# A change to a kernel

A Trainium2 kernel in raw Bass. Each change is traced through the code before it is run; then its result is given, and at the end why.

## The inputs

From the reference program:

~~~python
D_MODEL = 1024
BATCH = 1
SEQ = 1024
DEPTH = 1
D_FF = 2816
POOL_WIDTH = D_MODEL // 2
POOL_WINDOWS = (2, 4, 8, 16)
N_POOL_GROUPS = len(POOL_WINDOWS)
POOL_GROUP = POOL_WIDTH // N_POOL_GROUPS
N_SB_HEADS = 8
SB_HEAD_DIM = 64
SB_WIDTH = N_SB_HEADS * SB_HEAD_DIM
Q_BLOCK = 128
IN_WIDTH = POOL_WIDTH + 3 * SB_WIDTH + 2 * D_MODEL
RMS_EPS = 1e-6
kernel_name = "macaron_pool_stickbreaking_gated_hybrid"
_drawn_inputs = setup_inputs
def setup_inputs(seed: int = 0) -> dict:
    key = jax.random.key(seed)
    ks = jax.random.split(key, 20)
    f32 = jnp.float32
    def w(k, shape, fan_in):
        return jax.random.normal(k, shape, f32) * (fan_in ** -0.5)
    def gain(k, shape):
        return 1.0 + 0.05 * jax.random.normal(k, shape, f32)
    L = DEPTH
    return {
        "x": jax.random.normal(ks[0], (BATCH, SEQ, D_MODEL), f32),
        "ffn1_norm": gain(ks[1], (L, D_MODEL)),
        "ffn1_w_gate_up": w(ks[2], (L, D_MODEL, 2 * D_FF), D_MODEL),
        "ffn1_w_down": w(ks[3], (L, D_FF, D_MODEL), D_FF),
        "mix_norm": gain(ks[4], (L, D_MODEL)),
        "w_in": w(ks[5], (L, D_MODEL, IN_WIDTH), D_MODEL),
        "pool_w_group": w(ks[6], (L, N_POOL_GROUPS, POOL_GROUP, POOL_GROUP), POOL_GROUP),
        "pool_scale": gain(ks[7], (L, POOL_WIDTH)),
        "w_branch_pool": w(ks[8], (L, POOL_WIDTH, D_MODEL), POOL_WIDTH),
        "w_branch_attn": w(ks[9], (L, SB_WIDTH, D_MODEL), SB_WIDTH),
        "w_out": w(ks[10], (L, D_MODEL, D_MODEL), D_MODEL),
        "ffn2_norm": gain(ks[11], (L, D_MODEL)),
        "ffn2_w_gate_up": w(ks[12], (L, D_MODEL, 2 * D_FF), D_MODEL),
        "ffn2_w_down": w(ks[13], (L, D_FF, D_MODEL), D_FF),
        "final_norm": gain(ks[14], (D_MODEL,)),
    }
def setup_inputs(seed=0):
    import zlib
    import numpy as np
    out = dict(_drawn_inputs(seed))
    spreads = {}
    factors = {'pool_scale': 2.817, 'ffn2_norm': 3.247}
    for name, (base, spread) in spreads.items():
        noise = np.random.default_rng([zlib.crc32(name.encode()), seed]).standard_normal(out[name].shape)
        drawn = base * np.exp(spread * noise) if base else spread * noise
        out[name] = __import__('jax').numpy.asarray(drawn.astype(out[name].dtype))
    for name, factor in factors.items():
        out[name] = (out[name] * factor).astype(out[name].dtype)
    return out
~~~

## The kernel

This version passes the check below. Parts that the changes do not touch are left out, as marked.

~~~python
from contextlib import ExitStack
import concourse.bass as bass
from concourse import mybir
P = 128
SEQ, DM, DFF = 1024, 1024, 2816
PW, SBW, HD = 512, 512, 64
WINDOWS = (2, 4, 8, 16)
EPS = 1e-6
KT = DM // P
NT = SEQ // P
HALF = SEQ // 2
FT = DFF // P
PAIRS = FT // 2
BR = PW // P
QSCALE = float(HD) ** -0.5
PAD = max(WINDOWS)
# ... lines 17 to 29 left out
KF = FT // 2
# ... lines 31 to 39 left out
DEEP = (KF, KT // 2, KF)
# ... lines 41 to 59 left out
EARLY = 0
GATE_UNITS = tuple(((0, j), (0, j + 1)) for j in range(0, EARLY, 2)) + tuple(((0, j), (1, j)) for j in range(EARLY, KT))
# ... lines 62 to 67 left out
    return Q_B - 1 if g == U_V[1] else Q_B + g - U_B
TILE_ORDER = (7, 6, 1, 0, 5, 4, 3, 2)
# ... lines 70 to 80 stand in the diff
    return len(range(slot, before, 3))
def attention_tiles():
    tiles = []
    for pair in PAIR_ORDER:
        for e in range(2):
            for qt in TILE_ORDER:
                width = (qt + 1) * P
                chunks = [(0, width)] if width <= HALF else [(HALF, width), (0, HALF)]
                tiles.append(dict(head=len(tiles) // NT, pair=pair, e=e, qt=qt, width=width, chunks=chunks))
    return tiles
# ... lines 91 to 97 stand in the diff
GATE_PART = 3 * KT
# ... lines 99 to 105 stand in the diff
    shares[1] += 8
    marks, total = [0], 0
# ... lines 108 to 112 left out
GATE_MARKS = gate_marks()
def gate_step(index):
# ... lines 115 to 130 left out
def macaron_layer(nc, x, ffn1_norm, ffn1_w_gate_up, ffn1_w_down, mix_norm, w_in, pool_w_group, pool_scale,
# ... lines 132 to 135 left out
    FB = 4
    ctx = ExitStack()
    with ctx:
        base = (nc.sbuf_base + 31) // 32 * 32
        K = 1024
# ... lines 141 to 157 left out
        hn = at("hn", [P, 4, 2, DM], f32, base + 32 * K)
        xs = at("xs", [P, 4, 2, DM], f32, base + 88 * K)
        wa_lo, wa_raw, wa_hi = [], [], []
        for r, o in enumerate((120, 150)):
            lo, raw = both(f"wa_lo{r}", [P, 8, 4, P], base + o * K)
# ... lines 163 to 194 left out
        def operands(st, e):
            if st == 1:
                lo, raw, hi = out_places[out_at[e]]
                a, kf = DOWN[e // DEEP[1]][0], e % DEEP[1]
                return (lo[:, :], raw[:, :], hi[:, 0, :]), (m_lo[a][:, kf, :], m_of[a][:, kf, :], hi[:, 1, :])
            lo, raw, hi = slot_of(st, e)
# ... lines 201 to 206 left out
        def o_part(u, pair, th, rows=slice(0, P)):
            return u[rows, 2 * pair + th, 0:HALF]
        O_PARTS = [(pair, slice(0, 2)) for pair in PAIR_ORDER[:-1]] + [(PAIR_ORDER[-1], slice(th, th + 1)) for th in (1, 0)]
        def o_piece(u, i):
            pair, ths = O_PARTS[i]
# ... lines 212 to 243 left out
        ws_hi = at("ws_hi", [P, 8, 4, P], f32r, W0)
        ws_lo = at("ws_lo", [P, 8, 4, P], f32r, W0 + 16 * K)
        ws_raw = at("ws_raw", [P, 8, 4, P], f32, R0)
# ... lines 247 to 250 left out
        q_st = at("q_st", [P, 2, SEQ], f32r, o)
        k_hi2 = at("k_hi2", [P, 2, SEQ], f32r, o + 8192)
        k_lo2 = at("k_lo2", [P, 2, SEQ], f32r, o + 16384)
# ... lines 254 to 261 left out
        XP = PAD + SEQ
        xpad = [at(f"xpad{m}", [P, 2, XP], f32, X0 + 7936 + 2 * XP * FB * m) for m in range(2)]
        s_a = at("s_a", [P, XP], f32, o + 2 * XP * FB)
# ... lines 265 to 277 left out
        bank = ctx.enter_context(nc.psum_tensor("bank", [P, 8, HALF], f32))
        h_dram = nc.dram_tensor("h_dram", (NT, P, DM), f32, kind="Internal").ap()
        act_dram = nc.dram_tensor("act_dram", (KF, P, 8, HALF), f32, kind="Internal").ap()
        wo_dram = nc.dram_tensor("wo_dram", (KT // 2, P, 4, HALF), f32, kind="Internal").ap()
        wd_dram = nc.dram_tensor("wd_dram", (KF, P, 4, HALF), f32, kind="Internal").ap()
        qk_dram = nc.dram_tensor("qk_dram", (2, 4, P, 2 * SEQ), f32, kind="Internal").ap()
        v_dram = nc.dram_tensor("v_dram", (2, P, 2 * SEQ), f32, kind="Internal").ap()
        o_dram = nc.dram_tensor("o_dram", (2, BR, P, SEQ), f32, kind="Internal").ap()
        g_dram = nc.dram_tensor("g_dram", (KT, 2, P, 3, HALF), f32, kind="Internal").ap()
        def sem(name):
            return ctx.enter_context(nc.semaphore(name))
# ... lines 289 to 291 left out
        wo_in = [sem(f"wo_in{i}") for i in range(SLOTS)]
        dn_in = [sem(f"dn_in{i}") for i in range(SLOTS)]
# ... lines 294 to 299 stand in the diff
        gt_in = [sem(f"gt_in{i}") for i in range(4)]
# ... lines 301 to 305 left out
        ring_sp = [sem(f"ring_sp{i}") for i in range(3)]
# ... lines 307 to 310 left out
        const_set = sem("const_set")
# ... lines 312 to 335 left out
        mb_hi = sem("mb_hi")
        mb_lo = sem("mb_lo")
        mb_prod = sem("mb_prod")
        mb_copied = sem("mb_copied")
        mb_add = sem("mb_add")
# ... lines 341 to 364 left out
        sum_ok = sem("sum_ok")
# ... lines 366 to 416 left out
        def wd_use(which, kf, out=False):
# ... lines 418 to 430 left out
        def pool_block(w, par, slot, n=1):
            return w[:, par, slot // 4, 2 * (slot % 4):2 * (slot % 4 + n), :]
        def value_rows(w, par, kt, n=1):
            rows = w[:, par].rearrange("p a k f -> p (a k f)")[:, kt * HALF:(kt + n) * HALF]
            return rows.rearrange("p (k n) -> p k n", n=HALF)
# ... lines 436 to 438 left out
            return u[:, 4 * (block_ in (1, 2)):4 * (block_ in (1, 2)) + 4, block_ // 2 * HALF:(block_ // 2 + 1) * HALF]
# ... lines 440 to 446 stand in the diff
                for t in (2 * RING_AT[n], 2 * RING_AT[n] + 1):
# ... lines 448 to 463 stand in the diff
            return v_st[:, t % 4] if t else v_first[:, :]
# ... lines 465 to 467 left out
        def _(sp_):
# ... lines 469 to 482 left out
            def store_act(which, u, pair, r, plain=False):
# ... lines 484 to 487 left out
                sp_.dma_start(act_dram[pair][:, 2 * r:2 * r + 2, :], g[r][:, :, :]).then_inc(act_sp[r], 16)
# ... lines 489 to 511 left out
            def load_dn(which, e):
# ... lines 513 to 524 left out
                if w_src[0] == "w":
                    src = wd_rows[st][:, KF * w_src[1] + kf, w_src[2] * HALF:(w_src[2] + 1) * HALF]
                else:
                    src = wd_dram[kf][:, w_src[1], :]
                sp_.dma_start(w_raw_, src).then_inc(into, 16)
                sp_.dma_start(a_raw_, act_dram[kf][:, a_src, :]).then_inc(into, 16)
            def load_out(e):
# ... lines 532 to 537 left out
                if w_src[0] == "w":
                    src = wd_rows[1][:, DEEP[1] * w_src[1] + kf, w_src[2] * HALF:(w_src[2] + 1) * HALF]
                else:
                    src = wo_dram[kf][:, w_src[1], :]
# ... lines 542 to 732 left out
            def load_head(hn):
                pair, rows = PAIR_ORDER[hn // 2], slice(64 * (hn % 2), 64 * (hn % 2) + 64)
                top, low, slot = slice(0, 64), slice(64, P), hn % 2
                if hn >= 2:
                    sp_.wait_ge(z_ok, CHUNKS[NT * (hn - 1)])
                elif hn:
                    sp_.wait_ge(acc_ready, 4 * Q_GATE)
                else:
# ... lines 741 to 750 stand in the diff
                sp_.wait_ge(pv_ok, NT * (pair + 1))
                sp_.dma_start(v_w[:, pair].rearrange("p t e a c -> p (t e a c)").bitcast(f32), v_dram[pair]).then_inc(v_in[pair], 16)
# ... lines 753 to 771 left out
            def store_gate(fb):
                j, th, ab = GATE_BANKS[fb]
                kind, tile = GATE_UNITS[j][ab]
                if kind == 0:
                    sp_.wait_ge(gated, POOL_FBS.index(fb) + 1)
# ... lines 777 to 781 left out
            def store_o(pn):
                x_ = TILES[2 * pn]
                rows = slice(64 * x_["e"], 64 * x_["e"] + 64)
                cols = slice(x_["qt"] // 2 * 2 * P, (x_["qt"] // 2 + 1) * 2 * P)
                sp_.wait_ge(ohi, pn + 1)
                for part in range(2):
                    sp_.dma_start(o_dram[part, x_["pair"], rows, cols],
                                  ost[64 * part:64 * part + 64, pn % 2, :]).then_inc(o_sp[pn % 2], 16)
            LAST = PAIR_ORDER[-1]
            def load_output(i, rows, cols=slice(0, HALF)):
                pair, ths = O_PARTS[i]
                for part, dst in ((0, o_piece(u_hi, i).bitcast(f32)), (1, o_piece(xu, i))):
                    src = o_dram[part, pair, rows, ths.start * HALF:ths.stop * HALF].rearrange("p (t n) -> p t n", n=HALF)
                    sp_.dma_start(dst[rows, :, cols], src[:, :, cols]).then_inc(o_in[i], 16)
            def move_o(pn, i, cols):
                sp_.wait_ge(ohi, pn + 1)
                for part, dst in ((0, o_piece(u_hi, i).bitcast(f32)), (1, o_piece(xu, i))):
                    sp_.dma_start(dst[64:P, 0, cols], ost[64 * part:64 * part + 64, pn % 2, :]).then_inc(o_in[i], 16)
            for s in range(NA + DRAIN):
                if s % NT == 0 and 2 <= s // NT + 1 < HEADS:
                    load_head(s // NT + 1)
                for pair in range(2):
                    if s == NT * (2 + 2 * pair) + 4:
                        load_v(pair)
# ... lines 806 to 817 stand in the diff
                            sp_.wait_ge(o_sp[b], 32 * (NA // 4 - 2))
                        for i in range(3):
                            load_output(i, slice(0, P))
                        for i in range(3, 5):
                            load_output(i, slice(0, 64))
                    if s == NA:
                        for b in range(2):
                            sp_.wait_ge(o_sp[b], 32 * (NA // 4 - 1))
                            load_output(3 + b, slice(64, P), slice(HALF // 2 * (1 - b), HALF // 2 * (2 - b)))
# ... lines 827 to 840 left out
            sp_.wait_ge(pv_ok, NA // 2)
# ... lines 842 to 867 left out
        def _(pe):
# ... lines 869 to 887 left out
            def plain_part(r, dst, ab, th, cols, by_pass=False):
                for n in range(3 * KT):
                    kt, p = (n % KT, (0, 2, 1)[n // KT]) if by_pass else (n // 3, n % 3)
# ... lines 891 to 932 left out
            def product(i, s, r):
                place, hi, lo, (kind, slot) = PRODUCTS[i]
                dst = bank[:, 4 * s + place, :]
                for n in range(12):
                    kt, p = n // 3, n % 3
# ... lines 938 to 1024 left out
            def products(dst, w_slot, ab, rhs_hi, rhs_lo, part=(0, 3 * KT)):
                last = None
                for m in range(*part):
                    kt, p = m // 3, m % 3
# ... lines 1029 to 1057 left out
            def values(half, tiles):
# ... lines 1059 to 1061 left out
                for t in tiles:
# ... lines 1063 to 1068 left out
                    for n in range(3 * KT // 2):
                        kt, p = n // 3, n % 3
# ... lines 1071 to 1091 left out
            def branch_sum(b, weights, rhs_hi, rhs_lo):
                for n in range(3 * BR):
                    kt, p = n // 3, n % 3
# ... lines 1095 to 1097 left out
            def pool_branch_unit(u):
# ... lines 1099 to 1101 left out
                for i in range(7):
# ... lines 1103 to 1114 left out
                    for n in range(3 * BR // 2):
                        kt, p = n // 3, n % 3
# ... lines 1117 to 1127 left out
            def mix_unit(b):
                s = (b + 1) % 2
                for i in range(7):
                    place, hi, lo, (kind, slot) = PRODUCTS[i]
                    if b == 0 and i == 0:
                        pe.wait_ge(tr_free, 4 * NT)
                    if b == 1 and i in (0, 1, 3, 4):
                        wait_bank(place, Q_A[1] + 1)
                    if b >= 2 and i == 0:
                        pe.wait_ge(mb_copied, 2 * (b - 2) + 2)
# ... lines 1138 to 1144 stand in the diff
                        pe.wait_ge(mb_copied, 2 * b + 1)
                    if i >= 5:
                        pe.wait_ge(mb_add, 5 * b + i - 3)
                    for n in range(12):
                        kt, p = n // 3, n % 3
                        if kind == "b":
# ... lines 1151 to 1157 stand in the diff
                unit_quad(U_A[m], U_A[m] % 2, Q_A[m], fresh=m == 0)
            for b in range(NM):
# ... lines 1160 to 1169 left out
            def gate_parts(first, end):
                for g in range(first, end):
                    fb, m = g // GATE_PART, g % GATE_PART
                    j, th, ab = GATE_BANKS[fb]
                    if m == 0:
                        if fb == GATE_FIRST[j]:
                            pe.wait_ge(whi, U_GATE + j + 1)
                            pe.wait_ge(wlo, U_GATE + j + 1)
                        if fb >= 2:
                            pe.wait_ge(gate_free[fb % 2], fb // 2)
                    cols = slice(th * HALF, (th + 1) * HALF)
                    last = products(bank[:, 4 + fb % 2, :], j % 2, ab, lambda kt: u_hi[:, kt, cols],
                                    lambda kt: u_lo[:, kt, cols], part=(m, m + 1))
                    if m == GATE_PART - 1:
                        last.then_inc(gate_ready, 1)
            def logits(n, part):
# ... lines 1186 to 1192 stand in the diff
                if c == 2:
                    wait_bank(0, Q_GATE)
                if c >= 3:
                    pe.wait_ge(sg_ok, c - 2)
                b, w = (6 + c % 3) % 8, c1 - c0
                nc.tensor.matmul(bank[:, b, 0:w], q_st[:, slot, qs], k_hi2[:, slot, c0:c1], start=True, stop=False,
                                 skip_group_check=True)
                last = nc.tensor.matmul(bank[:, b, 0:w], q_st[:, slot, qs], k_lo2[:, slot, c0:c1], start=False,
                                        stop=True, skip_group_check=True)
                last.then_inc(z_ok, 1)
            def turn(n):
                x_ = TILES[n]
                pe.wait_ge(a_ok, n + 1)
                for part in range(len(x_["chunks"])):
                    tb = CHUNKS[n] + part
                    if tb >= 2:
                        pe.wait_ge(alo, tb - 1)
                    else:
                        wait_bank(1 + tb, Q_GATE)
                    for kb in range(4 * part, min(4 * part + 4, x_["qt"] + 1)):
                        last = nc.tensor.transpose(bank[:, 1 + tb % 2, (kb % 4) * P:(kb % 4 + 1) * P],
                                                   weights_of(n)[:, kb * P:(kb + 1) * P], ident[:, :])
                    last.then_inc(t_ok, 1)
            def weigh(pn):
                x_ = TILES[2 * pn]
                slot, qp = x_["pair"] % 2, x_["qt"] // 2
                pe.wait_ge(alo, CHUNKS[2 * pn + 2])
                if pn:
                    pe.wait_ge(ohi, pn)
                else:
                    wait_bank(3, Q_GATE)
                if x_["pair"] < 2 and pn % NT == 0:
                    pe.wait_ge(v_in[slot], 16)
                for kb in range(2 * qp + 2):
                    c0 = 0 if kb <= 2 * qp else P
                    dst, values = bank[:, 3, c0:2 * P], v_w[:, slot, kb, x_["e"]].rearrange("p a c -> p (a c)")
                    nc.tensor.matmul(dst, values, at_hi[:, kb, c0:], start=kb == 0, stop=False, skip_group_check=True)
                    last = nc.tensor.matmul(dst, values, at_lo[:, kb, c0:], start=False, stop=kb == 2 * qp + 1,
                                            skip_group_check=True)
                last.then_inc(pv_ok, 1)
            for b in range(2):
                wait_bank(b, Q_GATE - 1)
            for s in range(NA + DRAIN):
                g0, g1 = GATE_MARKS[s], GATE_MARKS[s + 1]
# ... lines 1237 to 1256 stand in the diff
                for th in (1, 0) if j == 0 else (0, 1):
                    b = branch_bank(j, th)
# ... lines 1259 to 1263 left out
                    branch_sum(b, lambda w, kt: w[:, par, 0, kt, :],
                               lambda kt: o_part(u_hi, kt, th), lambda kt: o_part(u_lo, kt, th))
            pe.wait_ge(sg_ok, CHUNKS[NA])
            for j in range(KT):
                branch_tile(j, j % 2, j // 2)
            pe.wait_ge(alo, CHUNKS[NA])
            pe.wait_ge(ohi, NA // 2)
# ... lines 1271 to 1274 left out
        def _(act):
# ... lines 1276 to 1362 left out
            def dn_hi_of(st, e):
                lo, raw, hi = operands_flat(st, e)
# ... lines 1365 to 1487 left out
            def mix_hi(b, g):
                if g in (0, 3):
                    act.wait_ge(mb_in, 32 * (b + 1))
# ... lines 1491 to 1500 stand in the diff
                nc.scalar.activation(mix_dst(b, 0, 0), bank[:, 4 * ((b + 1) % 2), :], ACT.Copy).then_inc(mb_copied, 1)
            def mix_second(b):
                act.wait_ge(mb_prod, 7 * b + 3)
                if b:
                    act.wait_ge(mb_add, 5 * b)
                nc.scalar.activation(mid[:, :], bank[:, 4 * ((b + 1) % 2), :], ACT.Copy).then_inc(mb_copied, 1)
            def mix_post(b, a, th, adds):
                kind = MIX_UNITS[b][0]
                if kind == "xp":
                    return
                act.wait_ge(mb_add, 5 * b + adds)
                if kind == "gate":
                    nc.scalar.activation(mix_dst(b, a, th), mix_dst(b, a, th), ACT.Sigmoid).then_inc(mb_post, 1)
                else:
                    nc.scalar.activation(ring_hi[tile_of(b, a) % 3][:, th * HALF:(th + 1) * HALF], mix_dst(b, a, th), ACT.Copy,
# ... lines 1516 to 1528 stand in the diff
                if b + 1 < NM:
                    mix_hi(b + 1, 2)
                mix_post(b, 0, 1, 4)
            def values_hi(half):
                par = U_V[half] % 2
                act.wait_ge(raw_in[par], 32 * (U_V[half] // 2 + 1))
                act.wait_ge(mb_prod, 7 * NM - (0 if half else 3))
                nc.scalar.activation(w_hi[:, par], w_raw[:, par], ACT.Copy).then_inc(whi, 1)
            def take_v(t):
# ... lines 1538 to 1544 stand in the diff
                nc.scalar.activation(v_w[:, :, t, :, 0, :], acc[:, 1], ACT.Copy)
                if t > 4:
                    act.wait_ge(v_sp[b], 16)
                nc.scalar.activation(value_place(t)[:, :, :, 0, :], acc[:, 0], ACT.Copy).then_inc(ev_hi, 1)
            def pool_hi(m, ab):
                act.wait_ge(sum_ok, 2 * m + ab + 1)
                if m == 1:
                    act.wait_ge(acc_ready, G_READY[0] + 3)
                nc.scalar.activation(y_hi[:, ab, :], (s_a if ab else s_b)[:, PAD:], ACT.Copy).then_inc(yhi, 1)
# ... lines 1554 to 1593 left out
                take_first(0, b)
            mix_sums_hi(2, 3)
# ... lines 1596 to 1609 stand in the diff
            values_hi(1)
            pool_hi(0, 0)
            act.wait_ge(pool_in, 48)
            act.wait_ge(mb_add, 5 * NM)
            nc.scalar.activation(wg_hi[:, :, :], wg_raw[:, :, :], ACT.Copy).then_inc(wghi, 1)
            pool_hi(0, 1)
            take_v(0)
            take_v(1)
# ... lines 1618 to 1645 left out
            def betas(n):
                x_ = TILES[n]
# ... lines 1648 to 1661 left out
            def turned_hi(n):
                x_ = TILES[n]
                if n >= 2:
                    act.wait_ge(pv_ok, n // 2)
                for part in range(len(x_["chunks"])):
                    tb, kbs = CHUNKS[n] + part, slice(4 * part, min(4 * part + 4, x_["qt"] + 1))
                    act.wait_ge(t_ok, tb + 1)
                    nb, c0 = kbs.stop - kbs.start, (x_["qt"] % 2) * P
                    nc.scalar.activation(at_hi[:, kbs, c0:c0 + P],
                                         bank[:, 1 + tb % 2, 0:nb * P].rearrange("p (k c) -> p k c", k=nb),
                                         ACT.Copy).then_inc(ahi, 1)
            def take_o(pn):
                act.wait_ge(pv_ok, pn + 1)
                if pn >= 2:
                    act.wait_ge(o_sp[pn % 2], 32 * (pn // 2))
                nc.scalar.activation(ost[:, pn % 2, :], bank[:, 3, 0:2 * P], ACT.Copy).then_inc(ohi, 1)
            def split_piece(j, piece):
# ... lines 1679 to 1685 left out
                ab, kts = 2 * piece // PIECES, slice(KT // 2 * (piece % 2), KT // 2 * (piece % 2 + 1))
                nc.scalar.activation(w_hi[:, par, ab, kts, :], w_raw[:, par, ab, kts, :],
                                     ACT.Copy).then_inc(whi if piece == PIECES - 1 else wpiece, 1)
            def stage_gate(fb):
                act.wait_ge(gate_ready, fb + 1)
                if fb >= 2:
# ... lines 1692 to 1701 stand in the diff
                    continue
                for fb in BANKS_DONE[s]:
# ... lines 1704 to 1728 left out
        def _(dve):
            def flat(ap):
                return ap.rearrange("p a k f -> p (a k f)") if len(ap.shape) == 4 else ap.rearrange("p k f -> p (k f)")
            def low(dst, raw, hi):
                return nc.vector.tensor_tensor(dst, raw, hi.bitcast(f32), ALU.subtract)
# ... lines 1734 to 1748 left out
            def take_lo(k, t):
                n, cols = NT * k + t, slice(t % 4 * P, (t % 4 + 1) * P)
                for j in range(2):
# ... lines 1752 to 1754 left out
                    if k == 1:
                        wide = slice(t * P, (t + 1) * P)
                        dst, hi = u_lo[:, 4 * j:4 * j + 4, wide], u_hi[:, 4 * j:4 * j + 4, wide]
                    else:
                        i = u_block(4 * j, t // 4)
                        dst = lo_b[:, i:i + 4, cols]
                        hi = hi_b12[:, :, cols] if i == 12 else hi_b[:, i:i + 4, cols]
# ... lines 1762 to 1772 left out
            def sums_of_u_lo(which, p):
                dve.wait_ge(t_hi, 4 * which + p + 1)
                dst, raw, hi = (t[:, p].rearrange("p s k c -> p (s k c)") for t in (lo_t, raw_t, hi_t))
# ... lines 1776 to 2040 left out
            def take_v(t):
                hi_taken()
                acc = bank[:, (t + 4) % 8, :].rearrange("p (m s e c) -> p m s e c", m=2, s=2, e=2)
                nc.vector.tensor_tensor(v_w[:, :, t, :, 1, :], acc[:, 1], v_w[:, :, t, :, 0, :].bitcast(f32), ALU.subtract)
                nc.vector.tensor_tensor(value_place(t)[:, :, :, 1, :], acc[:, 0], value_place(t)[:, :, :, 0, :].bitcast(f32),
                                        ALU.subtract).then_inc(acc_free[t % 4], 1)
            def take_group(m):
                for b in range(4):
# ... lines 2049 to 2051 left out
                    nc.vector.scalar_tensor_tensor(
                        out=yp_lo[:, g, cols], in0=bank[:, 4 * m + b, :], scalar=pscale[:, g:g + 1],
                        in1=yp_hi[:, yp_block(g), cols].bitcast(f32), op0=ALU.mult, op1=ALU.subtract).then_inc(acc_free[b], 1)
# ... lines 2055 to 2068 left out
            def mix_sums_lo(n, slot):
                dve.wait_ge(rt_sum, 4)
                dve.wait_ge(rt_hi, n)
                low(tu_lo[:, slot], tu_raw[:, slot], tu_hi[:, slot]).then_inc(rt_lo, 1)
            def mix_weight_sums(b):
                a11, a12, s2, s1, s3, s4, a21, a22 = (ws_raw[:, s].rearrange("p k f -> p (k f)") for s in range(8))
                dve.wait_ge(mb_in, 32 * (b + 1))
                nc.vector.tensor_tensor(s1, a21, a22, ALU.add).then_inc(mb_sum, 1)
                dve.wait_ge(mb_sum, 4 * b + 1)
                nc.vector.tensor_tensor(s2, s1, a11, ALU.subtract).then_inc(mb_sum, 1)
                nc.vector.tensor_tensor(s3, a11, a21, ALU.subtract).then_inc(mb_sum, 1)
# ... lines 2080 to 2087 stand in the diff
                dst = mix_dst(b, 0, 0)
                nc.vector.tensor_tensor(dst, bank[:, 4 * ((b + 1) % 2) + 1, :], dst, ALU.add).then_inc(mb_add, 1)
            def mix_c22(b, part):
                dst, s = mix_dst(b, 1, 1), (b + 1) % 2
                if part:
                    dve.wait_ge(mb_prod, 7 * b + 5)
# ... lines 2094 to 2100 stand in the diff
                    nc.vector.tensor_tensor(dst, bank[:, 4 * s + 2, :], mid[:, :], ALU.add).then_inc(mb_add, 1)
            def mix_c12(b):
                dve.wait_ge(mb_prod, 7 * b + 6)
                nc.vector.tensor_tensor(mix_dst(b, 0, 1), bank[:, 4 * ((b + 1) % 2) + 2, :], mid[:, :], ALU.add).then_inc(mb_add, 1)
            def mix_c21(b):
                dve.wait_ge(mb_prod, 7 * b + 7)
                nc.vector.tensor_tensor(mix_dst(b, 1, 0), bank[:, 4 * ((b + 1) % 2) + 3, :], mid[:, :], ALU.add).then_inc(mb_add, 1)
            def mix_out(b, a, th, posts):
                if MIX_UNITS[b][0] != "qk":
                    return
                dve.wait_ge(mb_post, 4 * b + posts)
                n, cols = tile_of(b, a) % 3, slice(th * HALF, (th + 1) * HALF)
                nc.vector.scalar_tensor_tensor(out=ring_lo[n][:, cols], in0=ring_raw[n][:, cols], scalar=1.0 if a else QSCALE,
                                               in1=ring_hi[n][:, cols].bitcast(f32), op0=ALU.mult, op1=ALU.subtract).then_inc(mb_out, 1)
# ... lines 2115 to 2131 stand in the diff
                    mix_lo(b + 1, 2)
# ... lines 2133 to 2137 left out
                ins.then_inc(chain, 1)
                dve.wait_ge(chain, links[0])
# ... lines 2140 to 2150 stand in the diff
                    src, dst, width = dst[:, :], (s_b if dst is s_a else s_a), 2 * width
# ... lines 2152 to 2158 stand in the diff
                dve.wait_ge(yhi, 2 * m + ab + 1)
                nc.vector.tensor_tensor(y_lo[:, ab, :], (s_a if ab else s_b)[:, PAD:XP], y_hi[:, ab, :].bitcast(f32),
# ... lines 2161 to 2167 left out
            def pool_weight_sums(u):
                par = (U_B + u) % 2
                a11, a12, s2, s1, s3, s4, a21, a22 = (flat(pool_block(w_raw, par, s)) for s in range(8))
                dve.wait_ge(raw_in[par], 32 * ((U_B + u) // 2 + 1))
                nc.vector.tensor_tensor(s1, a21, a22, ALU.add).then_inc(pool_sum, 1)
                dve.wait_ge(pool_sum, 4 * u + 1)
                nc.vector.tensor_tensor(s2, s1, a11, ALU.subtract).then_inc(pool_sum, 1)
                nc.vector.tensor_tensor(s3, a11, a21, ALU.subtract).then_inc(pool_sum, 1)
                dve.wait_ge(pool_sum, 4 * u + 2)
                nc.vector.tensor_tensor(s4, a12, s2, ALU.subtract).then_inc(pool_sum, 1)
# ... lines 2178 to 2194 left out
            def sums_of_y_lo(n, slot):
                dve.wait_ge(rt_hi, 4 + n)
                low(yt_lo[:, slot], yt_raw[:, slot], yt_hi[:, slot]).then_inc(rt_lo, 1)
# ... lines 2198 to 2238 left out
            mix_weight_sums(0)
            mix_sums_lo(1, 2)
# ... lines 2241 to 2254 stand in the diff
            mix_c21(NM - 1)
            pool_tile(0, 0)
# ... lines 2257 to 2262 left out
            take_v(0)
            take_v(1)
# ... lines 2265 to 2267 left out
            take_v(2)
            take_v(3)
# ... lines 2270 to 2283 stand in the diff
                    pool_c11(u)
                split_static(U_B + u + 1)
# ... lines 2286 to 2288 left out
                if u + 2 < KT // 2:
                    pool_weight_sums(u + 2)
# ... lines 2291 to 2294 left out
            def weigh_keys(n):
# ... lines 2296 to 2300 left out
                nc.vector.tensor_tensor_scan(tail_p[:, 0:w][:, ::-1], keep[:, n % 2, 0:w][:, ::-1],
                                             zero_col[:, :].to_broadcast([P, w]), 1.0, ALU.mult, ALU.add).then_inc(scan_ok, 1)
                dve.wait_ge(scan_ok, n + 1)
                b = weights_of(n)[:, 0:w - 1]
                nc.vector.tensor_tensor(b, b, tail_p[:, 1:w], ALU.mult).then_inc(a_ok, 1)
            def turned_lo(n):
                x_ = TILES[n]
                for part in range(len(x_["chunks"])):
                    tb, kbs = CHUNKS[n] + part, slice(4 * part, min(4 * part + 4, x_["qt"] + 1))
                    dve.wait_ge(ahi, tb + 1)
                    nb, c0 = kbs.stop - kbs.start, (x_["qt"] % 2) * P
                    nc.vector.tensor_tensor(at_lo[:, kbs, c0:c0 + P],
                                            bank[:, 1 + tb % 2, 0:nb * P].rearrange("p (k c) -> p k c", k=nb),
                                            at_hi[:, kbs, c0:c0 + P].bitcast(f32), ALU.subtract).then_inc(alo, 1)
            def split_piece(j, piece):
# ... lines 2316 to 2320 left out
                ab, kts = 2 * piece // PIECES, slice(KT // 2 * (piece % 2), KT // 2 * (piece % 2 + 1))
                last = nc.vector.tensor_tensor(flat(w_lo[:, par, ab, kts, :]), flat(w_raw[:, par, ab, kts, :]),
                                               flat(w_hi[:, par, ab, kts, :]).bitcast(f32), ALU.subtract)
# ... lines 2324 to 2336 stand in the diff
                pair, ths = O_PARTS[i]
                dve.wait_ge(o_in[i], 32 if i < 3 else 96)
                nc.vector.tensor_tensor(o_piece(xu, i), o_piece(u_hi, i).bitcast(f32), o_piece(xu, i), ALU.add).then_inc(o_sum, 1)
            def outputs_lo(i):
                dve.wait_ge(o_hi, i + 1)
                low(o_piece(u_lo, i), o_piece(xu, i), o_piece(u_hi, i)).then_inc(o_lo, 1)
            for i in range(len(O_PARTS)):
# ... lines 2344 to 2346 left out
                if i == 2:
                    dve.wait_ge(whi, U_C + 1)
                    nc.vector.tensor_tensor(flat(w_lo[:, KT % 2, 0, 0:BR]), flat(w_raw[:, KT % 2, 0, 0:BR]),
                                            flat(w_hi[:, KT % 2, 0, 0:BR]).bitcast(f32), ALU.subtract).then_inc(wlo, 1)
            outputs_lo(len(O_PARTS) - 1)
            def gate_attention(n, th):
# ... lines 2353 to 2358 left out
                nc.vector.tensor_tensor(gates[:, 0, :], gate_place(n, th)[:, HALF:2 * HALF], bank[:, 4 + b, :],
                                        ALU.mult).then_inc(acc_free[b], 1)
# ... lines 2361 to 2374 left out
            def split_branch(j):
                dve.wait_ge(whi, U_C + j + 1)
                dst, raw, hi = (flat(w[:, j % 2, 0, 0:BR]) for w in (w_lo, w_raw, w_hi))
# ... lines 2378 to 2395 left out
        def _(pool):
            def norm_rows(k):
                for pos in range(NT):
# ... lines 2399 to 2408 left out
                    if n == 0:
                        pool.wait_ge(const_set, 1)
                    nc.gpsimd.tensor_tensor(rstd[:, k, t:t + 1], mean_eps[:, k, t:t + 1], minus_half[:, :],
                                            ALU.pow).then_inc(rstd_ok, 1)
            nc.gpsimd.iota(pos_i[:, :], pattern=[[1, PAD]], base=1, channel_multiplier=0).then_inc(pos_set, 1)
            nc.gpsimd.memset(minus_half[:, :], -0.5).then_inc(const_set, 1)
            nc.gpsimd.memset(zeros_f[:, :], 0.0).then_inc(const_set, 1)
            nc.gpsimd.memset(zero_col[:, :], 0.0).then_inc(const_set, 1)
            pool.wait_ge(const_set, 3)
            nc.gpsimd.affine_select(out=ident[:, :], in_=zeros_f[:, :], compare_op=ALU.not_equal, fill=1.0, base=0,
                                    pattern=[[-1, P]], channel_multiplier=1).then_inc(const_set, 1)
# ... lines 2420 to 2426 left out
            for t in (6, 7):
# ... lines 2428 to 2435 stand in the diff
            def mask_diagonal(n):
                w = TILES[n]["width"]
# ... lines 2438 to 2441 left out
            def gate_pool(i):
# ... lines 2443 to 2445 left out
                nc.gpsimd.tensor_tensor(gst[:, fb % 2, :], gst[:, fb % 2, :], pool_y[:, i % 2, :], ALU.mult).then_inc(gated, 1)
# ... lines 2447 to 2474 left out
~~~

## The check

Each version is built for the chip and then run in the instruction-level simulator with its race detector on. The run must end, and the outputs must be finite and agree with the reference within bounds. A version can fail by a data race, a semaphore race, a deadlock, NaN or inf, wrong values, a read of memory that it has not written, or a refusal by the build. The simulator fills memory that was never written with NaN and refuses most reads of bytes that still belong to an earlier tile.

## Change 1, to the kernel above

~~~diff
--- before.py
+++ after.py
@@ -70,11 +70,12 @@
 PAIR_ORDER = (2, 3, 0, 1)
 HEADS = 2 * len(PAIR_ORDER)
 MIX_UNITS = (tuple(("qk", pair) for pair in PAIR_ORDER[2:]) + tuple(("gate", j) for j in range(0, EARLY, 2))
-             + (("xp", 0), ("xp", 1)))
+             + (("xp", 1), ("xp", 0)))
 NM = len(MIX_UNITS)
 FIRST_TILE = 4
-RING_AT = (1, 0, 2)
 RING_TILES = FIRST_TILE + 2 * (NM - 2)
+RING_AT = tuple((RING_TILES - 1 - i) % 3 for i in range(3))
+RING_LAST = tuple(RING_AT.index(i) for i in range(3))
 def tile_of(b, a):
     return FIRST_TILE + 2 * b + a
 def ring_uses(slot, before=RING_TILES):
@@ -91,7 +92,8 @@
 TILES = attention_tiles()
 NA = len(TILES)
 CHUNKS = [sum(len(x["chunks"]) for x in TILES[:n]) for n in range(NA + 1)]
-DRAIN = 4
+DRAIN = 5
+LAG = 3
 GATE_BANKS = ([(j, th, ab) for j in range(NG - 2) for th in range(2) for ab in range(2)]
               + [(j, th, ab) for th in range(2) for j in (NG - 2, NG - 1) for ab in range(2)])
 POOL_FBS = [fb for fb, (j, th, ab) in enumerate(GATE_BANKS) if GATE_UNITS[j][ab][0] == 0]
@@ -99,7 +101,7 @@
 GATE_ALL = len(GATE_BANKS) * GATE_PART
 GATE_TAIL = 44
 HEAD_SHARE = 16
-SHARE = {7: 8, 6: 16, 1: 16, 0: 11, 5: 4, 4: 12, 3: 13, 2: 12}
+SHARE = {7: 7, 6: 10, 1: 16, 0: 4, 5: 4, 4: 5, 3: 11, 2: 9}
 def gate_marks():
     shares = [SHARE[x["qt"]] for x in TILES] + [4] * DRAIN
     shares[0] += HEAD_SHARE
@@ -294,6 +296,7 @@
         wd_in = sem("wd_in")
         raw_in = [sem(f"raw_in{i}") for i in range(2)]
         pool_in = sem("pool_in")
+        half_in = sem("half_in")
         head_in = [sem(f"head_in{i}") for i in range(2)]
         v_in = [sem(f"v_in{i}") for i in range(2)]
         o_in = [sem(f"o_in{i}") for i in range(5)]
@@ -440,7 +443,7 @@
         def mix_dst(b, a, th):
             kind, which = MIX_UNITS[b]
             if kind == "xp":
-                return xpad[which][:, a, PAD + th * HALF:PAD + (th + 1) * HALF]
+                return xpad[which][:, a if which == 0 else 1 - a, PAD + th * HALF:PAD + (th + 1) * HALF]
             return ring_raw[tile_of(b, a) % 3][:, th * HALF:(th + 1) * HALF]
         def ring_free(engine, n):
             if n < 3:
@@ -448,16 +451,20 @@
                     engine.wait_ge(h_sp[t], 16)
             else:
                 engine.wait_ge(ring_sp[n % 3], 32 * (n // 3))
-        def pads_free(engine, m):
-            engine.wait_ge(ring_sp[0], 32 * ring_uses(0))
-            engine.wait_ge(ring_sp[2 if m else 1], 32 * (ring_uses(2) if m else ring_uses(1, RING_TILES - (1 if EARLY else 0))))
+        def xpad_free(engine, m, a):
+            for place in (2, 1)[:2 - (a == 0)] if m else (1, 0):
+                engine.wait_ge(ring_sp[RING_LAST[place]], 32 * ring_uses(RING_LAST[place]))
         def mix_group(g):
             return slice(2 * g, 2 * g + 2) if g < 3 else slice(7, 8)
-        def mix_group_hi(g):
-            return slice(2 * g, 2 * g + 2) if g < 3 else slice(6, 7)
+        def mix_place(b, g):
+            return slice(2 * g, 2 * g + 2) if g < 3 else slice(6 + b % 2, 7 + b % 2)
+        def mix_order(b, g):
+            return 4 * b + (1, 3, 4, 2)[g]
         def mix_free(engine, b, g):
-            if b:
-                engine.wait_ge(mb_prod, 7 * (b - 1) + (2, 4, 6, 7)[g])
+            if b and g < 3:
+                engine.wait_ge(mb_prod, 7 * (b - 1) + 2 * g + 2)
+            elif b >= 2:
+                engine.wait_ge(mb_prod, 7 * (b - 1))
             else:
                 engine.wait_ge(acc_ready, 4 if g < 2 else 8)
         def value_place(t):
@@ -741,10 +748,11 @@
                     sp_.wait_ge(pool_prod, 6 * (KT // 2 - 1) + 4)
                     for i in range(3):
                         sp_.wait_ge(ring_sp[i], 32 * ring_uses(i))
-                for dst, part, cols in ((q_st[top], 0, 0), (q_st[low], 1, 0), (k_hi2[top], 0, SEQ),
-                                        (k_hi2[low], 0, SEQ), (k_lo2[top], 1, SEQ), (k_lo2[low], 1, SEQ)):
-                    sp_.dma_start(dst[:, slot, :].bitcast(f32),
-                                  qk_dram[part, pair, rows, cols:cols + SEQ]).then_inc(head_in[slot], 16)
+                for c0, c1 in ((HALF, SEQ), (0, HALF)) if hn == 0 else ((0, SEQ),):
+                    for dst, part, cols in ((q_st[top], 0, 0), (q_st[low], 1, 0), (k_hi2[top], 0, SEQ),
+                                            (k_hi2[low], 0, SEQ), (k_lo2[top], 1, SEQ), (k_lo2[low], 1, SEQ)):
+                        sp_.dma_start(dst[:, slot, c0:c1].bitcast(f32),
+                                      qk_dram[part, pair, rows, cols + c0:cols + c1]).then_inc(head_in[slot] if c0 == 0 else half_in, 16)
             def load_v(pair):
                 for i in range(4):
                     sp_.wait_ge(v_sp[i], 32)
@@ -806,12 +814,12 @@
                 if s:
                     for fb in BANKS_DONE[s - 1]:
                         store_gate(fb)
-                    if s == NA:
+                    if s == NA + 1:
                         move_o(NA // 2 - 2, 3, slice(0, HALF // 2))
-                    elif s == NA + 2:
+                    elif s == NA + 3:
                         move_o(NA // 2 - 1, 4, slice(HALF // 2, HALF))
-                    elif s >= 4 and s % 2 == 0:
-                        store_o((s - 4) // 2)
+                    elif s >= LAG + 2 and s % 2:
+                        store_o((s - LAG - 2) // 2)
                     if s == O_STEP:
                         sp_.wait_ge(gate_ready, TH0_DONE + 1)
                         for b in range(2):
@@ -1138,7 +1146,7 @@
                     if b >= 2 and i in (1, 3, 4):
                         pe.wait_ge(mb_add, 5 * (b - 2) + (1 if i == 1 else i + 1))
                     if i % 2 == 0:
-                        pe.wait_ge(mb_lo, 4 * b + i // 2 + 1)
+                        pe.wait_ge(mb_lo, mix_order(b, i // 2))
                     if b == 0 and i in (2, 3, 4, 6):
                         pe.wait_ge(rt_lo, {2: 1, 3: 2, 4: 3, 6: 4}[i])
                     if i == 2:
@@ -1151,7 +1159,7 @@
                             rhs = u_part(u_lo if p == 1 else u_hi, slot)[:, kt, :]
                         else:
                             rhs = (tu_lo if p == 1 else tu_hi)[:, slot, kt, :]
-                        last = nc.tensor.matmul(bank[:, 4 * s + place, :], ws_lo[:, lo, kt, :] if p == 2 else ws_hi[:, hi, kt, :], rhs,
+                        last = nc.tensor.matmul(bank[:, 4 * s + place, :], (ws_lo if p == 2 else ws_hi)[:, 6 + b % 2 if i == 6 else lo, kt, :], rhs,
                                                 start=n == 0 and i != 2 and i < 5, stop=n == 11, skip_group_check=True)
                     last.then_inc(mb_prod, 1)
             for m in range(2):
@@ -1186,7 +1194,9 @@
                 x_ = TILES[n]
                 slot, qs = x_["head"] % 2, slice(x_["qt"] * P, (x_["qt"] + 1) * P)
                 c, (c0, c1) = CHUNKS[n] + part, x_["chunks"][part]
-                if n % NT == 0 and part == 0:
+                if n == 0 and part == 0:
+                    pe.wait_ge(half_in, 96)
+                elif n % NT == 0 and part == (n == 0):
                     pe.wait_ge(head_in[slot], 96 * (x_["head"] // 2 + 1))
                 if c in (0, 1):
                     wait_bank(2 + c, Q_GATE - 1)
@@ -1237,20 +1247,20 @@
                 if s == NA + DRAIN - 1:
                     gate_parts(g0, g1)
                     continue
-                cut = g0 + (g1 - g0) // 2
-                gate_parts(g0, cut)
-                if s >= 4 and s % 2 == 0:
-                    weigh((s - 4) // 2)
-                if 2 <= s < NA + 2:
-                    turn(s - 2)
+                if s >= LAG + 2 and s % 2:
+                    weigh((s - LAG - 2) // 2)
+                if LAG <= s < NA + LAG:
+                    turn(s - LAG)
                 if s < NA:
                     n = len(TILES[s]["chunks"])
+                    first = g0 + (g1 - g0) // 2 if s == 0 else g0
+                    gate_parts(g0, first)
                     for part in range(n):
-                        a0, a1 = (cut + (g1 - cut) * (part + k) // n for k in range(2))
+                        a0, a1 = (first + (g1 - first) * (part + k) // n for k in range(2))
                         logits(s, part)
                         gate_parts(a0, a1)
                 else:
-                    gate_parts(cut, g1)
+                    gate_parts(g0, g1)
             def branch_tile(j, par, i):
                 pe.wait_ge(whi, U_C + j + 1)
                 pe.wait_ge(wlo, U_C + j + 1)
@@ -1491,10 +1501,10 @@
                 else:
                     act.wait_ge(mb_sum, 4 * b + 2 * g)
                 mix_free(act, b, g)
-                nc.scalar.activation(ws_hi[:, mix_group_hi(g)], ws_raw[:, mix_group(g)], ACT.Copy).then_inc(mb_hi, 1)
+                nc.scalar.activation(ws_hi[:, mix_place(b, g)], ws_raw[:, mix_group(g)], ACT.Copy).then_inc(mb_hi, 1)
             def mix_first(b):
                 if MIX_UNITS[b][0] == "xp":
-                    pads_free(act, MIX_UNITS[b][1])
+                    xpad_free(act, MIX_UNITS[b][1], 0)
                 else:
                     ring_free(act, tile_of(b, 0))
                 act.wait_ge(mb_prod, 7 * b + 1)
@@ -1516,13 +1526,16 @@
                                          scale=1.0 if a else QSCALE).then_inc(mb_post, 1)
             def mix_unit(b):
                 if b:
-                    mix_hi(b, 3)
                     mix_post(b - 1, 1, 0, 5)
                 mix_first(b)
-                if b + 1 < NM:
+                if b and b + 1 < NM:
                     mix_hi(b + 1, 0)
+                    mix_hi(b + 1, 3)
                 mix_post(b, 0, 0, 1)
                 mix_second(b)
+                if b == 0:
+                    mix_hi(b + 1, 0)
+                    mix_hi(b + 1, 3)
                 if b + 1 < NM:
                     mix_hi(b + 1, 1)
                 mix_post(b, 1, 1, 3)
@@ -1538,7 +1551,7 @@
                 b, acc = t % 4, bank[:, (t + 4) % 8, :].rearrange("p (m s e c) -> p m s e c", m=2, s=2, e=2)
                 if t == 0:
                     act.wait_ge(ylo, 2)
-                    act.wait_ge(ring_sp[1], 32 * ring_uses(1))
+                    act.wait_ge(ring_sp[RING_LAST[0]], 32 * ring_uses(RING_LAST[0]))
                 if t == NT - 1:
                     act.wait_ge(ylo, 4)
                 act.wait_ge(acc_ready, V_READY[t])
@@ -1596,14 +1609,14 @@
             mix_sums_hi(0, 3)
             mix_hi(0, 0)
             take_first(1, 0)
-            mix_hi(0, 1)
             mix_sums_hi(3, 3)
             take_first(1, 1)
             mix_sums_hi(1, 4)
             take_first(1, 2)
             take_first(1, 3)
+            mix_hi(0, 3)
+            mix_hi(0, 1)
             mix_hi(0, 2)
-            mix_hi(0, 3)
             for b in range(NM):
                 mix_unit(b)
             values_hi(0)
@@ -1692,10 +1705,10 @@
                     act.wait_ge(g_sp[fb % 2], 16 * (fb // 2))
                 nc.scalar.activation(gst[:, fb % 2, :], bank[:, 4 + fb % 2, :], ACT.Sigmoid).then_inc(gate_free[fb % 2], 1)
             for s in range(NA + DRAIN):
-                if s >= 4 and s % 2 == 0:
-                    take_o((s - 4) // 2)
-                if 2 <= s < NA + 2:
-                    turned_hi(s - 2)
+                if s >= LAG + 2 and s % 2:
+                    take_o((s - LAG - 2) // 2)
+                if LAG <= s < NA + LAG:
+                    turned_hi(s - LAG)
                 if s < NA:
                     betas(s)
                 if s == NA + DRAIN - 1:
@@ -2080,8 +2093,8 @@
                 dve.wait_ge(mb_sum, 4 * b + 2)
                 nc.vector.tensor_tensor(s4, a12, s2, ALU.subtract).then_inc(mb_sum, 1)
             def mix_lo(b, g):
-                dve.wait_ge(mb_hi, 4 * b + g + 1)
-                low(flat(ws_lo[:, mix_group(g)]), flat(ws_raw[:, mix_group(g)]), flat(ws_hi[:, mix_group_hi(g)])).then_inc(mb_lo, 1)
+                dve.wait_ge(mb_hi, mix_order(b, g))
+                low(flat(ws_lo[:, mix_place(b, g)]), flat(ws_raw[:, mix_group(g)]), flat(ws_hi[:, mix_place(b, g)])).then_inc(mb_lo, 1)
             def mix_c11(b):
                 dve.wait_ge(mb_copied, 2 * b + 1)
                 dve.wait_ge(mb_prod, 7 * b + 2)
@@ -2094,7 +2107,9 @@
                     dve.wait_ge(mb_add, 5 * b + 2)
                     nc.vector.tensor_tensor(dst, bank[:, 4 * s + 3, :], dst, ALU.add).then_inc(mb_add, 1)
                 else:
-                    if MIX_UNITS[b][0] != "xp":
+                    if MIX_UNITS[b][0] == "xp":
+                        xpad_free(dve, MIX_UNITS[b][1], 1)
+                    else:
                         ring_free(dve, tile_of(b, 1))
                     dve.wait_ge(mb_copied, 2 * b + 2)
                     dve.wait_ge(mb_prod, 7 * b + 4)
@@ -2115,17 +2130,23 @@
             def mix_unit(b):
                 if b:
                     mix_c21(b - 1)
-                    mix_lo(b, 3)
                     mix_out(b - 1, 1, 0, 4)
                 mix_c11(b)
-                if b + 1 < NM:
+                if b and b + 1 < NM:
                     mix_weight_sums(b + 1)
                     mix_lo(b + 1, 0)
+                    mix_lo(b + 1, 3)
                 mix_out(b, 0, 0, 1)
                 mix_c22(b, 0)
+                if b == 0:
+                    mix_weight_sums(b + 1)
+                    mix_c22(b, 1)
+                    mix_lo(b + 1, 0)
+                    mix_lo(b + 1, 3)
                 if b + 1 < NM:
                     mix_lo(b + 1, 1)
-                mix_c22(b, 1)
+                if b:
+                    mix_c22(b, 1)
                 mix_out(b, 1, 1, 2)
                 mix_c12(b)
                 if b + 1 < NM:
@@ -2140,11 +2161,11 @@
             def pool_tile(m, ab):
                 gi = 2 * m + ab
                 w = WINDOWS[gi]
-                dve.wait_ge(mb_add, 5 * (NM - 1 + m))
-                dve.wait_ge(const_set, 5 + m)
+                dve.wait_ge(mb_add, 5 * NM)
+                dve.wait_ge(const_set, 6)
                 if gi:
                     dve.wait_ge(ylo, gi)
-                src, dst, width = xpad[m][:, ab, :], s_a, 1
+                src, dst, width = xpad[m][:, ab if m == 0 else 1 - ab, :], s_a, 1
                 while width < w:
                     lo = 2 * width - 1
                     link(nc.vector.tensor_tensor(dst[:, lo:XP], src[:, lo:XP], src[:, lo - width:XP - width], ALU.add))
@@ -2152,7 +2173,7 @@
                 link(nc.vector.scalar_tensor_tensor(out=src[:, PAD:PAD + w], in0=src[:, PAD:PAD + w], scalar=float(w),
                                                     in1=pos_r[:, 0:w], op0=ALU.mult, op1=ALU.mult))
                 nc.vector.scalar_tensor_tensor(out=dst[:, PAD:XP], in0=src[:, PAD:XP], scalar=1.0 / w,
-                                               in1=xpad[m][:, ab, PAD:XP], op0=ALU.mult, op1=ALU.subtract).then_inc(sum_ok, 1)
+                                               in1=xpad[m][:, ab if m == 0 else 1 - ab, PAD:XP], op0=ALU.mult, op1=ALU.subtract).then_inc(sum_ok, 1)
                 assert dst is (s_a if ab else s_b)
                 return dst
             def pool_lo(m, ab):
@@ -2241,14 +2262,14 @@
             mix_sums_lo(2, 0)
             mix_lo(0, 0)
             take_first(1, 0)
-            mix_lo(0, 1)
             mix_sums_lo(3, 3)
             take_first(1, 1)
             mix_sums_lo(4, 1)
             take_first(1, 2)
             take_first(1, 3)
+            mix_lo(0, 3)
+            mix_lo(0, 1)
             mix_lo(0, 2)
-            mix_lo(0, 3)
             for b in range(NM):
                 mix_unit(b)
             split(U_V[0] % 2, U_V[0] + 1, None)
@@ -2270,14 +2291,14 @@
             pool_lo(1, 1)
             first_sum_of_y()
             pool_weight_sums(0)
+            pool_weight_sums(1)
             take_group(1)
             sums_of_y()
+            take_v(4)
             split(U_B % 2, U_B + 1, None)
             sums_of_y_lo(1, 0)
-            pool_weight_sums(1)
-            for t in range(4, NT):
-                if t > 4:
-                    sums_of_y_lo(t - 3, (2, 3, 1)[t - 5])
+            for t in range(5, NT):
+                sums_of_y_lo(t - 3, (2, 3, 1)[t - 5])
                 take_v(t)
             for u in range(KT // 2):
                 if u == 0:
@@ -2324,13 +2345,10 @@
                 if piece == PIECES - 1:
                     last.then_inc(wlo, 1)
             for s in range(NA + DRAIN):
-                turned_first = 2 <= s <= NA and TILES[s - 1]["qt"] in (1, 5, 3)
-                if turned_first:
-                    turned_lo(s - 2)
                 if 1 <= s <= NA:
                     weigh_keys(s - 1)
-                if 2 <= s < NA + 2 and not turned_first:
-                    turned_lo(s - 2)
+                if LAG <= s < NA + LAG:
+                    turned_lo(s - LAG)
                 for j, piece in PIECES_AT[s]:
                     split_piece(j, piece)
             def outputs_sum(i):
@@ -2428,8 +2446,8 @@
                 pool.wait_ge(h_sp[t], 16)
             pool.wait_ge(xn_ok, 2 * NT)
             mix_raw(0)
-            for m in range(2):
-                pads_free(pool, m)
+            for m in (1, 0):
+                xpad_free(pool, m, 1)
                 nc.gpsimd.memset(xpad[m][:, :, 0:PAD], 0.0).then_inc(const_set, 1)
             def weights_of(n):
                 return a2[:, :] if n % 3 == 2 else a[:, n % 3, :]
~~~

### Trace

1. Hunks in order.
- `MIX_UNITS` puts xp 1 before xp 0; `RING_AT` is computed; `RING_LAST` is new.
- `DRAIN` becomes 5, `LAG` is 3, and `SHARE` is re-weighted.
- New semaphore `half_in`.
- `mix_dst` flips the row of xpad[1]; `xpad_free`, `mix_place`, `mix_order` and `mix_free` are new or rewritten.
- `load_head(0)` loads in halves; SP moves its `store_o`/`move_o` steps.
- PE changes its `mb_lo` waits, the slot of product 6, the `logits` waits and the step order.
- ACT and DVE change their mix order, their waits for ring slots and the attention lag.
- `pool_tile` changes its waits and rows; DVE moves `pool_weight_sums(1)` and `take_v(4)`; Pool memsets the pads of m=1 first.

2. Constants. NM=4 and RING_TILES=8. RING_AT = (7%3, 6%3, 5%3) = (1,0,2), the old value, and RING_LAST = (1,0,2). `ring_uses` gives 3, 3, 2. The wait in `take_v` is therefore still ring_sp[1] >= 96.

3. Does `xpad_free(m, a)` cover the bytes? xpad[0] starts at X0+7936 and each xpad is 2*1040*4 = 8320 bytes. xpad[1] row 0 is X0+16256..20416 and row 1 is X0+20416..24576. The old waits used rings 0,1 for m=0 and rings 0,2 for m=1, which fits places of 8192 bytes. Row 1 of xpad[1] then lies in place 2 alone and row 0 touches place 1 by 128 bytes. With the flip, a=0 goes to row 1 and waits only ring_sp[2] >= 64; a=1 goes to row 0 and waits rings 2 and 0. m=0 waits rings 0 and 1 on both engines. The c12 and c21 writes come on DVE after its own wait in `mix_c22(b,0)`. The byte ranges match.

4. Can those waits starve? Unit 2 needs tile 5 (unit 0) and then tile 6 (unit 1, a=0). Unit 3 needs tile 7, whose last `mix_out(1,1,0,4)` is at the start of DVE unit 2. All producers come earlier, and the old unit 2 already waited for rings 0 and 1 in full.

5. Does `pool_tile` read the right rows? Group 2*m+ab reads row ab for m=0 and 1-ab for m=1, the same map as `mix_dst`. It waits mb_add >= 20, which all four units give (5 each). const_set was 4 before the pads and reaches 6 after both memsets. Pad columns 0..15 of both rows are written before that.

6. Group 3 weights. Raw slot 7 goes to slot 6+b%2 of both `ws_hi` and `ws_lo`. The PE index parses as `(6 + b % 2) if i == 6 else lo`, for hi too. Do hi and lo agree for i<6? Groups 0 to 2 were written to the same slots in both arrays by the old `mix_group_hi`, so the old operands needed equal indices. Product 6 gets slot 6,7,6,7 for b=0..3, where `mix_place` writes.

7. Reuse of those slots. For b=2, g=3 waits mb_prod >= 7, unit 0 complete; b=3 waits 14, unit 1 complete. b=0,1 wait acc_ready 8. `mix_lo` inherits this through mb_hi. ws_hi slot 7 and ws_lo slot 6 are newly written bytes, inside tensors already allocated; any other tensor put in them would be in left-out lines.

8. Counts. The order of issue is 0,3,1,2 on ACT and DVE, both for unit 0 in the prologue and for b+1 in `mix_unit`. `mix_order` gives 1,3,4,2 for g=0..3. For b=0, PE waits mb_lo 1, 3, 4, 2 at i=0,2,4,6. For b=3 it waits 13, 15, 16, 14. Correct. SP's reload of `ws_raw` is left out, so whether it counts on a partial mb_lo cannot be seen.

9. Deadlock in unit 0? DVE runs c11, out, c22 part 0 (mb_prod 4, add 2), sums of unit 1 (mb_in 64), c22 part 1 (mb_prod 5, add 3), then lo 0,3,1. ACT runs first, post, second, then hi 0,3,1; hi 1 waits mb_sum 6 and mb_prod 4. PE product 5 waits mb_add 2 and product 6 waits 3, both reached without waiting on lo. Middle unit 2: hi(3,3) waits mb_prod 14, already met; hi(3,1) waits 18, product 3 of unit 2, which needs only older sums. In unit 3 nothing is prefetched. No cycle.

10. `values_hi(0)` waits mb_prod 25, after products 0 to 3 of unit 3. Its half of `w_hi` could collide with slot 7 only if it were the upper half; that half was already used by products 4 to 6 before the change, so it must be the lower.

11. Split load of head 0. Six DMAs of HALF..SEQ give half_in 96, six of 0..HALF give head_in[0] 96. Tile 0 is qt=7: q columns 896..1023 and chunk (512,1024) need only the upper half. Part 1 matches `part == (n == 0)` and waits 96. For n=8, part 0 equals False and waits. For n=16 the wait is 192 = 96+96. The counts agree. The Trainium skill says DMA completion is known only at the full increment, and each wait is on the full sum.

12. Attention lag. At step s PE does weigh((s-5)//2) on odd s, turn(s-3), logits(s). weigh(0) at 5 needs tiles 0 and 1, taken low at steps 3 and 4. A middle trip, s=33: weigh(14) needs tiles 28 and 29, low at 31 and 32. Last: turn(63) at 66, weigh(31) at 67; step 68 only gates.
Are the three weight slots enough? betas(s) writes slot s%3, last held by tile s-3. ACT runs turned_hi(s-3) first, which waits t_ok of that tile. Closed exactly at the limit.

13. at_hi: turned_hi(n) waits pv_ok n//2. For n=2 this is at step 5, and PE issues weigh(0) at step 5 ahead of turn(2). turn waits alo from the previous step's `turned_lo`. No cycle.

14. SP: store_o(0..29) at 5..63, move_o(30) at 65, move_o(31) at 67, matching take_o. At 64 SP waits 480 = 15 stores per parity, all issued by 63. At `O_STEP` it waits 448, so store_o(27) at step 59 must be issued; `O_STEP` and the tail of `gate_marks` are left out. If the shares are scaled to 724 parts, bank 27 ends near step 61, after 59.

15. Gates: a bank is reused 25 parts after the earlier one ends. Under the same scaling step 1 has 18 shares, about 23 parts, and later steps before the last at most about 20; step 0 has about 29 but starts only banks 0 and 1. `stage_gate` keeps up in those steps.

16. DVE move: `pool_weight_sums(1)` needs raw of U_B+1, whose buffer was U_B-1's, already split before `take_v(4)` in the old order too. pool_sum stands at 4 from u=0, so its waits 5 and 6 are its own. `take_v(4)` keeps its place after `take_group(1)` in the eviction order and needs only the value weights, not U_B's split.

17. Forecast: no fault is found in the printed lines. The riskiest new access is ACT's write of the reused attention weight slot under a lag of 3, closed by `act.wait_ge(t_ok, tb + 1)` in `turned_hi` before `betas(s)`. What remains uncertain sits in left-out lines: the `ws_raw` reload, `O_STEP` and whatever borders slot 7. A pass is expected.

Verdict before the run: it passes the check (chance of passing: 77 in 100).

### Result

The version passed the check. It also gave the right result on a Trainium2 chip.

## Why change 1 passed

A near version failed with a semaphore race:

~~~text
SemaphoreRace: PE (I-4940) waits for semaphore $127 head_in0 >= 96, which can be met by SP (I-958) (incremented it to 16), SP (I-959) (incremented it to 32), SP (I-960) (incremented it to 48), SP (I-961) (incremented it to 64), SP (I-962) (incremented it to 80), SP (I-963) (incremented it to 96) and also by SP (I-962) (incremented it to 80), SP (I-963) (incremented it to 96), SP (I-964) (incremented it to 112), SP (I-965) (incremented it to 128), SP (I-966) (incremented it to 144), SP (I-967) (incremented it to 160): on hardware the wait may pass after either.
~~~

From that version to this one:

~~~diff
--- before.py
+++ after.py
@@ -297,4 +297,5 @@
         raw_in = [sem(f"raw_in{i}") for i in range(2)]
         pool_in = sem("pool_in")
+        half_in = sem("half_in")
         head_in = [sem(f"head_in{i}") for i in range(2)]
         v_in = [sem(f"v_in{i}") for i in range(2)]
@@ -752,5 +753,5 @@
                                             (k_hi2[low], 0, SEQ), (k_lo2[top], 1, SEQ), (k_lo2[low], 1, SEQ)):
                         sp_.dma_start(dst[:, slot, c0:c1].bitcast(f32),
-                                      qk_dram[part, pair, rows, cols + c0:cols + c1]).then_inc(head_in[slot], 16)
+                                      qk_dram[part, pair, rows, cols + c0:cols + c1]).then_inc(head_in[slot] if c0 == 0 else half_in, 16)
             def load_v(pair):
                 for i in range(4):
@@ -1194,8 +1195,8 @@
                 slot, qs = x_["head"] % 2, slice(x_["qt"] * P, (x_["qt"] + 1) * P)
                 c, (c0, c1) = CHUNKS[n] + part, x_["chunks"][part]
-                if n == 0:
-                    pe.wait_ge(head_in[slot], 96 * (part + 1))
-                elif n % NT == 0 and part == 0:
-                    pe.wait_ge(head_in[slot], 96 * (x_["head"] // 2 + 1 + (slot == 0)))
+                if n == 0 and part == 0:
+                    pe.wait_ge(half_in, 96)
+                elif n % NT == 0 and part == (n == 0):
+                    pe.wait_ge(head_in[slot], 96 * (x_["head"] // 2 + 1))
                 if c in (0, 1):
                     wait_bank(2 + c, Q_GATE - 1)
~~~

The easiest place to break was the split load of head 0. `load_head(0)` now issues twelve DMAs, six for columns `HALF..SEQ` and six for `0..HALF`, and PE starts on the first six alone. The line that keeps it right is `.then_inc(head_in[slot] if c0 == 0 else half_in, 16)`, with PE waiting `half_in` at 96 for part 0 and `head_in` at 96 for part 1. Each wait equals everything its semaphore can hold by then: 6 × 16 = 96.

Head 2 adds another 96 to `head_in[0]`. It is loaded only after `sp_.wait_ge(z_ok, CHUNKS[NT * (hn - 1)])`, so after head 0's logits, and PE waits for 192.

The near version put all twelve on `head_in[slot]` and waited for `96 * (part + 1)`. Its message lists I-958 to I-963 as one way to reach 96. Another is a set ending with I-964 to I-967, from the second six. The wait could therefore pass before the upper half had landed.

The deciding rule is in the message, and a skill page agrees. With DMAs in flight on one semaphore, a later one's early engine increments can fill the count, so only a full sum that nothing else can supply proves arrival. Whether the near version reads stale data on a chip was not run.

The trace in hindsight. Step 11 decided it: it counted six DMAs on each semaphore, checked `part == (n == 0)` for tiles 0, 8 and 16, and matched 96, 96 and 192 to full sums. It did not name the `z_ok` wait that keeps head 2's increments away from head 0's wait.



Steps 3 (where the ring places lie), 6, 7, 8, 10, 14, 15 and 16 rested partly on left-out lines. The pass settles, for this run, the doubts left open: the reload of `ws_raw`, `O_STEP` against `store_o(27)`, the newly written slots of `ws_hi` and `ws_lo`, and the lower-half guess for `w_hi`. The chip run also gave the right result.

To carry over. When one load is split so that a consumer can start on its first part, check that no DMA of the later part can add to the semaphore the first wait reads before that wait passes, unless its increments are ordered after the ones that wait counts. Otherwise a threshold equal to the first part's count does not prove that part has landed.
